# Twelve-stage network of gated feed-forward blocks and attention and convolution mixers

A Trainium2 kernel in raw Bass, and a series of changes to it. Each change is traced through the code, then its result is given.

Twelve stages are either feed-forward blocks of 22 weight triples or mixers that project, attend or convolve, and project back. The sync queue streams triples into the four slots of `ring`; `ring_load` counts arrivals per slot, and `triple_used` lets a load reuse a slot. In a feed-forward stage the tensor engine fills the two banks of `pw`, the scalar engine applies Silu, the vector engine writes `act_in`, and the tensor engine accumulates the result in `acc`. A loop of five passes with four triples each carries most of this, and some stages also sum modulation groups inside it. Semaphores order every exchange between the engines and the DMA queues.

## The inputs

The reference program's inputs, by name, type and shape:

~~~text
x: float32 [1, 256, 1024]
c: float32 [1, 1024]
rel_table: float32 [32, 8]
norm_g: float32 [2, 3, 1024]
w_mod: float32 [2, 1024, 9216]
b_mod: float32 [2, 9216]
w_in: float32 [2, 1024, 2304]
w_out: float32 [2, 1024, 1024]
ffn_w1: float32 [2, 2, 1024, 2752]
ffn_w3: float32 [2, 2, 1024, 2752]
ffn_w2: float32 [2, 2, 2752, 1024]
a_qk_g: float32 [1, 2, 64]
a_sink: float32 [1, 8]
b_conv_w: float32 [1, 3, 512]
b_conv_b: float32 [1, 512]
c_qk_g: float32 [1, 2, 64]
d_conv_w: float32 [1, 3, 1536]
d_conv_b: float32 [1, 1536]
d_f_w1: float32 [1, 33, 64]
d_f_b1: float32 [1, 64]
d_f_w2: float32 [1, 64, 64]
d_f_b2: float32 [1, 64]
d_f_w3: float32 [1, 64, 64]
d_f_b3: float32 [1, 64]
d_f_w4: float32 [1, 64, 1024]
d_f_freq: float32 [1, 64]
d_skip: float32 [1, 512]
norm_g_2: float32 [2, 3, 1024]
final_g_2: float32 [1024]
rel_bias_table_2: float32 [32, 16]
ffn_w1_2: float32 [2, 2, 1024, 2816]
ffn_w3_2: float32 [2, 2, 1024, 2816]
ffn_w2_2: float32 [2, 2, 2816, 1024]
hyb_w_in_2: float32 [1, 1024, 2856]
hyb_cq_g_2: float32 [1, 256]
hyb_wq_b_2: float32 [1, 256, 512]
hyb_wq_idx_2: float32 [1, 256, 256]
hyb_w_out_2: float32 [1, 1024, 1024]
swa_w_in_2: float32 [1, 1024, 1280]
swa_sinks_2: float32 [1, 16]
swa_w_out_2: float32 [1, 1024, 1024]
~~~

## The kernel

This version passes the check below. Parts that the changes do not touch are left out, as marked.

~~~python
import math
from contextlib import ExitStack
import numpy as np
import concourse.bass as bass
from concourse import mybir
F32 = mybir.dt.float32
BF16 = mybir.dt.bfloat16
ALU = mybir.AluOpType
ACT = mybir.ActivationFunctionType
AX = mybir.AxisListType
P = 128
D = 1024
KD = D // P
S = 256
TT = S // P
NFF = 22
FPAD = NFF * P
HD = 64
EPS = 1e-6
NEG = -1e30
TAKEN = -3e38
SCALE = HD ** -0.5
IDX_SCALE = 32 ** -0.5 * 8 ** -0.5
TOPK = 64
RING = 4
LOOPS = 5
PER = 4
NMOD = 18
MOD0 = 3
MAGIC = 1.5 * 2.0 ** 23
TWO_PI_HI = 6.28125
TWO_PI_LO = 2 * math.pi - 6.28125
assert 1 + LOOPS * PER + 1 == NFF and PER % RING == 0
PAR = dict(cT=8, bmod=144, ng1=48, ng2=48, fg=8, aqg=2, cqg=2, bcw=12, bcb=4, dcw=36, dcb=12, skip=4,
           hcq=2, sinkA=8, sinkC=16, fw1=64, fw2=64, fw3=64, fw4=1024, fb=3, ff=1, tab1=8, tab2=16)
CST = dict(ident=128, anti=128, ones=128, blk=128, rot=128, cos=256, sin=256, C=512, S=512, Ci=512,
           Si=512, causal=512)
CST0 = dict(zT=256, oh=2048, decay=1024)
def offsets(widths):
    at, out = 0, {}
    for name, w in widths.items():
        out[name] = (at, w)
        at += w
    return out, at
PAR_AT, PAR_W = offsets(PAR)
CST_AT, CST_W = offsets(CST)
CST0_AT, CST0_W = offsets(CST0)
STAGES = [("ffn", 66), ("ab", 26), ("ffn", 66), ("ffn", 66), ("cd", 26), ("ffn", 66),
          ("ffn", 66), ("hy", 33), ("ffn", 66), ("ffn", 66), ("sw", 18), ("ffn", 66)]
FIRST = []
# ... lines 51 to 54 left out
NT = _n
def attention_heads(kind):
    if kind in ("ab", "cd"):
        return [(c, a, 4, 5, (c + 4 * a) if kind == "ab" else None, False,
                 (c + 4 * a) if kind == "ab" else None, c) for c in range(4) for a in range(2)]
    if kind == "hyA":
        return [(c, a, 4 + c, 8 + c, 2 * c + a, False, None, c) for c in range(4) for a in range(2)]
    if kind == "hyB":
        return [(c, a, 14 + c, 18 + c, 8 + 2 * c + a, True, None, 4 + c) for c in range(4) for a in range(2)]
    return [(c, a, 8, 9, c + 8 * a, False, 8 + c + 8 * a, c) for c in range(8) for a in range(2)]
MIXERS = {
# ... lines 66 to 71 left out
def build(nc, stream, wmod, par, cst, cst0, xT, out):
    scratch = nc.dram_tensor("bias_rows", (4, 16, 512), F32)
    with ExitStack() as ctx:
        def sb(name, shape, dt=F32):
            return ctx.enter_context(nc.sbuf_tensor(name, shape, dt))
        def sem(name):
            return ctx.enter_context(nc.semaphore(name))
# ... lines 79 to 101 left out
        KR = sb("KR", [P, TT, 512])
        KI = sb("KI", [P, TT, 512])
# ... lines 104 to 121 left out
        YR = wide[:, 4096:5120].rearrange("p (t c) -> p t c", t=TT)
        YN = wide[:, 5120:6144].rearrange("p (t c) -> p t c", t=TT)
# ... lines 124 to 126 left out
        def fh(l):
            return spare[0:64, 2048 + l * S:2048 + (l + 1) * S]
        def ft(i):
            return spare[0:64, 4864 + i * S:4864 + (i + 1) * S]
        acc = ctx.enter_context(nc.psum_tensor("acc", [P, 4 * 512], F32))
        pw = [ctx.enter_context(nc.psum_tensor(f"pw{i}", [P, 512], F32)) for i in range(2)]
        pmod = ctx.enter_context(nc.psum_tensor("pmod", [P, 512], F32))
        pssq = ctx.enter_context(nc.psum_tensor("pssq", [P, 512], F32))
        def sink_col(i):
            o = PAR_AT["sinkA"][0]
            return par_s[:, o + i:o + i + 1]
        def pa(name, i=0, w=1, rows=P):
            o, _ = PAR_AT[name]
            return par_s[0:rows, o + i:o + i + w]
        def cs(name, i=0, w=None, rows=P):
            o, full = CST_AT[name]
            return cst_s[0:rows, o + i:o + i + (full if w is None else w)]
        def c0(name, i=0, w=None, rows=P):
            o, full = CST0_AT[name]
            return cst0_s[0:rows, o + i:o + i + (full if w is None else w)]
# ... lines 147 to 156 left out
        filt_mm, filt_dve, filt_act = sem("filt_mm"), sem("filt_dve"), sem("filt_act")
        rows_ready, rows_saved, bias_in = sem("rows_ready"), sem("rows_saved"), sem("bias_in")
        sq_ready, ssq_ready, xn_ready, h_ready = sem("sq_ready"), sem("ssq_ready"), sem("xn_ready"), sem("h_ready")
        gu_ready, silu_done, act_ready = sem("gu_ready"), sem("silu_done"), sem("act_ready")
        x_updated = sem("x_updated")
        proj_mm, proj_evac = sem("proj_mm"), sem("proj_evac")
        mix_mm, mix_dve, mix_act = sem("mix_mm"), sem("mix_dve"), sem("mix_act")
        qk_ready, mask_ready = sem("qk_ready"), sem("mask_ready")
        scores_ready, nb_ready, exp_done, p_ready = sem("scores_ready"), sem("nb_ready"), sem("exp_done"), sem("p_ready")
        pT_ready, ptb_ready, pv_done, o_evac = sem("pT_ready"), sem("ptb_ready"), sem("pv_done"), sem("o_evac")
# ... lines 167 to 171 left out
        for i, (kind, _) in enumerate(STAGES):
            if kind == "ffn":
                ffn_no[i] = nf
                nf += 1
            else:
                proj_no[i], head_no[i] = np_, nh
                np_ += MIXERS[kind]["chunks"]
                nh += len(MIXERS[kind]["heads"])
        NSTAGE = len(STAGES)
        STAGE_OF = {kind: i for i, (kind, _) in enumerate(STAGES)}
        AFTER = [FIRST[i] + -(-blocks // 3) for i, (_, blocks) in enumerate(STAGES)]
        BIAS_IN = {"ab": 16, "hy": 48, "sw": 64}
        ROOT = {"filter": 1}
        for i, (kind, _) in enumerate(STAGES):
            ROOT["norm", i] = len(ROOT) + 1
            if kind in ("ab", "cd", "hy"):
                ROOT[kind] = len(ROOT) + 1
        ROOT["norm", NSTAGE] = len(ROOT) + 1
        MOD_STEP = [(0, 1, 2), (3, 4, 5), (6, 7), ()]
        def with_mod(i):
            return ffn_no[i] * LOOPS + MOD0 < NMOD
        block = ctx.enter_context(nc.Block())
        @block.sync
        def _(sp):
            sp.dma_start(par_s[:], par).then_inc(par_in, 16)
            sp.dma_start(cst0_s, cst0).then_inc(cst0_in, 16)
            sp.dma_start(cst_s[:], cst).then_inc(cst_in, 16)
            sp.dma_start(x[:], xT).then_inc(x_in, 16)
            def load_mod(g, k):
                if not isinstance(g, int) or g:
                    sp.wait_ge(mod_used, (g - 1) * KD + k + 1)
                src = wmod[g, k] if isinstance(g, int) else wmod[bass.ds(g, 1), k].rearrange("a p n -> p (a n)")
                sp.dma_start(modw[:, k, :], src).then_inc(mod_load[k], 16)
            def load_triple(t, slot):
                if not isinstance(t, int) or t >= RING:
                    sp.wait_ge(triple_used, t - (RING - 1))
                src = stream[t] if isinstance(t, int) else stream[bass.ds(t, 1)].rearrange("a p n -> p (a n)")
                sp.dma_start(ring[:, slot].rearrange("p b n -> p (b n)"), src).then_inc(ring_load[slot], 16)
            for g in range(MOD0):
                for k in range(KD):
                    load_mod(g, k)
            for i, (kind, blocks) in enumerate(STAGES):
                if kind != "ffn":
                    for t in range(FIRST[i], AFTER[i]):
                        load_triple(t, t % RING)
                    continue
                def steps(it):
                    for s in range(PER):
                        load_triple(it * PER + (FIRST[i] + 1 + s), (FIRST[i] + 1 + s) % RING)
                        if with_mod(i):
                            for k in MOD_STEP[s]:
                                load_mod(it + (MOD0 + LOOPS * ffn_no[i]), k)
                load_triple(FIRST[i], FIRST[i] % RING)
                if i == 0:
                    steps(0)
                with sp.Fori(int(i == 0), LOOPS) as it:
                    steps(it)
                load_triple(AFTER[i] - 1, (AFTER[i] - 1) % RING)
            sp.wait_ge(h_ready, KD * (NSTAGE + 1))
            sp.dma_start(out, h[:]).then_inc(out_saved, 16)
            sp.wait_ge(out_saved, 16)
        @block.gpsimd
        def _(pool):
            nc.gpsimd.memset(zeros[:], 0.0).then_inc(zeros_set, 1)
            pool.wait_ge(rows_ready, 4)
            for which, n in enumerate((8, 8, 8, 16)):
                pool.dma_start(scratch[which, 0:n, :], f_rows[0:n, which, :]).then_inc(rows_saved, 16)
            pool.wait_ge(rows_saved, 64)
            for sets, before in (([(0, 0, 8)], None), ([(1, 0, 8), (2, 8, 8)], "ab"), ([(3, 0, 16)], "hy")):
                if before is None:
                    pool.wait_ge(filt_mm, 5)
                    pool.wait_ge(filt_dve, 4)
                else:
                    pool.wait_ge(scores_ready, head_no[STAGE_OF[before]] + len(MIXERS[before]["heads"]))
                for which, at, count in sets:
# ... lines 247 to 251 left out
        def _(pe):
            mm = nc.tensor.matmul
            def await_triple(t, it=None):
                n = 16 * (t // RING + 1)
                pe.wait_ge(ring_load[t % RING], n if it is None else it * 16 + n)
            def filter_network():
                pe.wait_ge(par_in, 16)
# ... lines 259 to 279 left out
            def spectrum(a, b):
                for c, src in enumerate((a, b)):
                    for jt in range(TT):
                        for tt in range(TT):
                            m = mm(acc[:, (2 * c + jt) * 512:(2 * c + jt + 1) * 512],
                                   cs("CS"[c], tt * 256 + jt * P, P), src[:, tt, :], start=(tt == 0), stop=(tt == TT - 1))
                return m
            def mod_sum(g):
                pe.wait_ge(mod_used, (g + 1) * KD)
                if not isinstance(g, int) or g:
                    pe.wait_ge(mod_done, g)
                for j in range(KD):
                    m = mm(pmod[:, j:j + 1], macc[:, j * P:(j + 1) * P], cs("ones", 0, 1), start=True, stop=True)
                m.then_inc(mod_mm, 1)
            def sumsq(n):
                for k in range(KD):
                    pe.wait_ge(sq_ready, KD * n + k + 1)
                    m = mm(pssq[:, 0:S], cs("ones"), sq[:, k, :], start=(k == 0), stop=(k == KD - 1))
                m.then_inc(ssq_ready, 1)
            def ffn(i):
                f0, t0 = ffn_no[i] * NFF, FIRST[i]
                def up(j, it=None):
                    off = 0 if it is None else it * PER
                    await_triple(t0 + j, it)
                    if j:
                        pe.wait_ge(act_ready, off + (f0 + j - 1))
                    for b in range(2):
                        w = ring[:, (t0 + j) % RING, b, :].rearrange("p (k n) -> p k n", n=P)
                        for k in range(KD):
                            if j == 0 and b == 0:
                                pe.wait_ge(h_ready, KD * i + k + 1)
                            m = mm(pw[j % 2][:, b * S:(b + 1) * S], w[:, k, :], h[:, k, :],
                                   start=(b == 0 and k == 0), stop=(k == KD - 1), skip_group_check=True)
                    m.then_inc(gu_ready, 1)
                def down(j, it=None):
                    off = 0 if it is None else it * PER
                    pe.wait_ge(act_ready, off + (f0 + j + 1))
                    for k in range(KD):
                        m = mm(accv[:, k, :], ring[:, (t0 + j) % RING, 2, k * P:(k + 1) * P], act_in[:, j % 2, :],
                               start=False, stop=(it is None and j == NFF - 1), skip_group_check=True)
                    m.then_inc(triple_used, 1)
                for b in range(4):
                    mm(acc[:, b * 512:(b + 1) * 512], zeros[:, 0:P], zeros[:], start=True, stop=False,
                       skip_group_check=True)
                up(0)
                with pe.Fori(0, LOOPS) as it:
                    for s in range(PER):
                        up(1 + s, it)
                        if s == PER - 1 and with_mod(i):
                            mod_sum(it + (MOD0 + LOOPS * ffn_no[i]))
                        down(s, it)
                up(NFF - 1)
                down(NFF - 2)
                down(NFF - 1)
            def project(i, kind):
                n0, m0 = proj_no[i], MIXERS[kind]
                for c in range(m0["chunks"]):
                    t = FIRST[i] + c // 3
                    if c % 3 == 0:
                        await_triple(t)
                    if c >= 2:
                        pe.wait_ge(proj_evac, n0 + c - 1)
                    w = ring[:, t % RING, c % 3, :].rearrange("p (k n) -> p k n", n=P)
                    bank = pw[c % 2]
                    def first_of_next():
                        if c and c % 3 == 0:
                            m.then_inc(triple_used, 1)
                    if c in m0["values"]:
                        for tt in range(TT):
                            for k in range(KD):
                                m = mm(bank[:, tt * P:(tt + 1) * P], h[:, k, tt * P:(tt + 1) * P], w[:, k, :],
                                       start=(tt == 0 and k == 0), stop=(k == KD - 1), skip_group_check=True)
                                if tt == k == 0:
                                    first_of_next()
                    else:
                        for k in range(KD):
                            if c == 0:
                                pe.wait_ge(h_ready, KD * i + k + 1)
                            m = mm(bank[:, 0:S], w[:, k, :], h[:, k, :], start=(k == 0), stop=(k == KD - 1))
                            if k == 0:
                                first_of_next()
                    m.then_inc(proj_mm, 1)
            def attention(i, kind):
                heads = MIXERS[kind]["heads"]
                pe.wait_ge(proj_evac, proj_no[i] + MIXERS[kind]["chunks"])
                if kind in ("ab", "cd"):
                    pe.wait_ge(qk_ready, 1 if kind == "ab" else 3)
                if kind in BIAS_IN:
                    pe.wait_ge(bias_in, BIAS_IN[kind])
                def scores(n):
                    qc, a, kc, vc, bias, masked, _, oc = heads[n]
                    g = head_no[i] + n
                    src = qb if masked else proj
                    if masked:
                        pe.wait_ge(mask_ready, 1)
                    if g >= 2:
                        pe.wait_ge(exp_done, g - 1)
                    for tt in range(TT):
                        o = pw[g % 2][:, tt * S:(tt + 1) * S]
                        m = mm(o, src[64 * a:64 * a + 64, qc, tt * P:(tt + 1) * P], proj[64 * a:64 * a + 64, kc, :],
                               start=(tt == 0), stop=(bias is None), skip_group_check=True)
                        if bias is not None:
                            m = mm(o, cs("anti"), biasT[:, bias, (1 - tt) * P:(1 - tt) * P + S], start=False,
                                   stop=not masked, skip_group_check=True)
                        if masked:
                            m = mm(o, cs("ident"), msk[:, tt, :], start=False, stop=True, skip_group_check=True)
                    m.then_inc(scores_ready, 1)
                def turn(n):
                    g = head_no[i] + n
                    pe.wait_ge(p_ready, g + 1)
                    if g >= 2:
                        pe.wait_ge(ptb_ready, g - 1)
                    for kt in range(TT):
                        for tt in range(TT):
                            o = (g % 2) * 512 + kt * S + tt * P
                            m = nc.tensor.transpose(acc[:, o:o + P], prob[:, g % 2, tt, kt * P:(kt + 1) * P], cs("ident"))
                    m.then_inc(pT_ready, 1)
                def values(n):
                    qc, a, kc, vc, bias, masked, _, oc = heads[n]
                    g = head_no[i] + n
                    pe.wait_ge(ptb_ready, g + 1)
                    if a == 0 and g // 2 >= 2:
                        pe.wait_ge(o_evac, g // 2 - 1)
                    o = 1024 + (g // 2 % 2) * 512
                    for kt in range(TT):
                        m = mm(acc[64 * a:64 * a + 64, o:o + S], proj[:, vc, kt * P + 64 * a:kt * P + 64 * a + 64],
                               probT[:, g % 2, kt * S:(kt + 1) * S], start=(kt == 0), stop=(kt == TT - 1))
                    m.then_inc(pv_done, 1)
# ... lines 408 to 414 left out
            def project_out(i, kind):
                lead = STAGES[i][1] - KD
                pe.wait_ge(o_evac, (head_no[i] + len(MIXERS[kind]["heads"])) // 2)
                for j in range(KD):
                    c = lead + j
                    t = FIRST[i] + c // 3
                    await_triple(t)
                    w = ring[:, t % RING, c % 3, :].rearrange("p (k n) -> p k n", n=P)
# ... lines 423 to 427 left out
            def head_norms(step):
                pe.wait_ge(mix_dve, step)
                for c in range(5):
                    m = mm(accv[:, c, :], cs("blk"), sqh[:, c, :], start=(c % 2 == 0), stop=True, skip_group_check=True)
                    if c == 0:
                        m.then_inc(triple_used, 1)
                m.then_inc(mix_mm, 1)
# ... lines 435 to 489 left out
            for i, (kind, blocks) in enumerate(STAGES):
# ... lines 491 to 494 left out
                project(i, kind)
                if kind == "ab":
                    head_norms(1)
                if kind == "cd":
# ... lines 499 to 510 left out
        def _(act):
            fn = nc.scalar.activation
            act.wait_ge(par_in, 16)
            fn(cond[:], pa("cT", 0, KD), ACT.Silu).then_inc(cond_done, 1)
            for which, n in enumerate((8, 8, 8, 16)):
                act.wait_ge(filt_mm, which + 1)
                fn(f_rows[0:n, which, :], acc[0:n, which * 512:(which + 1) * 512], ACT.Copy, scale=8.0).then_inc(rows_ready, 1)
            for l in range(3):
                act.wait_ge(filt_dve, l + 1)
                fn(fh(l), ft(0), ACT.Sin).then_inc(filt_act, 1)
            def root(what, t):
                act.wait_ge(recip_ready, ROOT[what])
                fn(t, t, ACT.Sqrt).then_inc(root_ready, 1)
            root("filter", norm_c)
            def shift_and_scale(n):
                root(("norm", n), rs[:])
                for k in range(KD):
                    act.wait_ge(xn_ready, KD * n + k + 1)
                    if n < 6:
                        ins = fn(h[:, k, :], h[:, k, :], ACT.Identity, scale=ada[:, 0, k:k + 1], bias=ada[:, 1, k:k + 1])
                    else:
                        g = pa("ng2", (n - 6) * KD + k) if n < NSTAGE else pa("fg", k)
                        ins = fn(h[:, k, :], h[:, k, :], ACT.Copy, scale=g)
                    ins.then_inc(h_ready, 1)
            def silu(f, j, it=None):
                off = 0 if it is None else it * PER
                act.wait_ge(gu_ready, off + (f * NFF + j + 1))
                fn(sig[:, j % 2, :], pw[j % 2][:, 0:S], ACT.Silu).then_inc(silu_done, 1)
            for i, (kind, blocks) in enumerate(STAGES):
                shift_and_scale(i)
                if kind == "ffn":
                    silu(ffn_no[i], 0)
                    with act.Fori(0, LOOPS) as it:
                        for s in range(PER):
                            silu(ffn_no[i], 1 + s, it)
                    silu(ffn_no[i], NFF - 1)
                    continue
                if kind == "ab":
                    act.wait_ge(rows_saved, 64)
                for c in range(MIXERS[kind]["chunks"]):
                    act.wait_ge(proj_mm, proj_no[i] + c + 1)
                    fn(proj[:, c, :], pw[c % 2][:, 0:S], ACT.Copy).then_inc(proj_evac, 1)
                if kind in ("ab", "cd"):
                    root(kind, sqh[:, 0:5, :])
                if kind == "cd":
                    act.wait_ge(mix_mm, 4)
                    fn(ztok.rearrange("p t c -> p (t c)"), acc[:, 0:1024], ACT.Copy).then_inc(mix_act, 1)
                if kind == "hy":
                    root("hy", rs[:])
                    act.wait_ge(mix_mm, 8)
                    fn(qb[:].rearrange("p c s -> p (c s)"), acc[:, 1024:2048], ACT.Copy)
                    fn(proj[:, 12:14, :].rearrange("p c s -> p (c s)"), acc[:, 0:512], ACT.Copy)
                    fn(widx[:].rearrange("p t e -> p (t e)"), pssq[:, 0:16], ACT.Copy, scale=IDX_SCALE).then_inc(mix_act, 1)
                    for r in range(4):
                        act.wait_ge(mix_mm, 9 + r)
                        if r >= 2:
                            act.wait_ge(mix_dve, 8 + r - 2)
                        fn(relu[:, r % 2], acc[:].rearrange("p (b s) -> p b s", b=4)[:, :, 0:S], ACT.Relu).then_inc(mix_act, 1)
                heads = MIXERS[kind]["heads"]
                for n in range(len(heads) + 1):
                    g = head_no[i] + n
                    if n < len(heads):
                        sink = heads[n][6]
                        act.wait_ge(nb_ready, g + 1)
                        if g >= 2:
                            act.wait_ge(pT_ready, g - 1)
                        for tt in range(TT):
                            ins = fn(prob[:, g % 2, tt, :], pw[g % 2][:, tt * S:(tt + 1) * S], ACT.Exp, scale=SCALE,
                                     bias=nbias[:, g % 2, tt:tt + 1], accum_out=den[:, g % 2, tt:tt + 1])
                        if sink is not None:
                            ins = fn(esink[:, g % 2, :], nbias[:, g % 2, :], ACT.Exp, bias=sink_col(sink))
                        ins.then_inc(exp_done, 1)
                    if n >= 1:
                        act.wait_ge(pT_ready, g)
                        if g >= 3:
                            act.wait_ge(pv_done, g - 2)
                        b = (g - 1) % 2
                        fn(probT[:, b, :], acc[:, b * 512:(b + 1) * 512], ACT.Copy).then_inc(ptb_ready, 1)
            shift_and_scale(NSTAGE)
        @block.vector
        def _(dve):
            v = nc.vector
            steps = [0]
            def done(ins):
                steps[0] += 1
                ins.then_inc(dve_step, 1)
                dve.wait_ge(dve_step, steps[0])
            def rsqrt(what, dst, src, scale):
                done(v.tensor_scalar(dst, src, scale, EPS, ALU.mult, ALU.add))
                v.reciprocal(dst, dst).then_inc(recip_ready, 1)
                dve.wait_ge(root_ready, ROOT[what])
            dve.wait_ge(par_in, 16)
            done(v.tensor_scalar(neg_sink[:], par_s[:, PAR_AT["sinkA"][0]:PAR_AT["sinkA"][0] + 24], -1.0, None, ALU.mult))
            def filter_network():
                for l in range(3):
# ... lines 606 to 610 left out
                    done(v.scalar_tensor_tensor(ft(2), ft(1), -TWO_PI_LO, ft(2), ALU.mult, ALU.add))
                    v.tensor_scalar(ft(0), ft(2), 3.1415925, -3.1415925, ALU.min, ALU.max).then_inc(filt_dve, 1)
                dve.wait_ge(cst0_in, 16)
                for d in range(2):
# ... lines 615 to 618 left out
                done(ins)
                done(v.memset(f_taps[0:1, 1, 0, :], 0.0))
                taps = f_taps.rearrange("p d t c -> p (d t) c")
                v.tensor_tensor(f_sq, taps, taps, ALU.mult).then_inc(filt_dve, 1)
# ... lines 623 to 627 left out
                for jt in range(TT):
                    v.tensor_tensor(KR[:, jt, :], acc[:, jt * 512:(jt + 1) * 512], norm_c, ALU.mult)
                    ins = v.tensor_tensor(KI[:, jt, :], acc[:, (2 + jt) * 512:(3 + jt) * 512], norm_c, ALU.mult)
                done(ins)
            def mod_block(g, k):
                dve.wait_ge(mod_load[k], (g + 1) * 16)
                if k == 0:
                    ins = v.tensor_scalar(macc[:], modw[:, 0, :], cond[:, 0:1], None, ALU.mult)
                else:
                    dve.wait_ge(mod_used, g * KD + k)
                    ins = v.scalar_tensor_tensor(macc[:], modw[:, k, :], cond[:, k:k + 1], macc[:], ALU.mult, ALU.add)
                ins.then_inc(mod_used, 1)
            def mod_finish(g):
                dve.wait_ge(mod_mm, g + 1)
                o = PAR_AT["bmod"][0]
                if isinstance(g, int):
                    dst, bias = modT[:, g, :], par_s[:, o + g * KD:o + (g + 1) * KD]
                else:
                    dst = modT[:, bass.ds(g, 1), :].rearrange("p a k -> p (a k)")
                    bias = par_s[:, bass.ds(g * KD + o, KD)]
                v.tensor_tensor(dst, pmod[:, 0:KD], bias, ALU.add).then_inc(mod_done, 1)
# ... lines 649 to 659 left out
                dve.wait_ge(ssq_ready, n + 1)
                rsqrt(("norm", n), rs[:], pssq[:, 0:S], 1.0 / D)
                for k in range(KD):
                    v.tensor_tensor(h[:, k, :], x[:, k, :], rs[:], ALU.mult).then_inc(xn_ready, 1)
            def residual(i):
                if i < 6:
                    dve.wait_ge(mod_done, 3 * i + 3)
                    done(v.tensor_scalar(ada[:, 2, :], modT[:, 3 * i + 2, :], 1.0 if i % 3 == 1 else 0.5, None, ALU.mult))
                dve.wait_ge(triple_used, AFTER[i])
                for k in range(KD):
                    gate = ada[:, 2, k:k + 1] if i < 6 else (1.0 if i % 3 == 1 else 0.5)
                    v.scalar_tensor_tensor(x[:, k, :], accv[:, k, :], gate, x[:, k, :], ALU.mult, ALU.add).then_inc(x_updated, 1)
            def ffn(i):
                f0, t0 = ffn_no[i] * NFF, FIRST[i]
                def gated(j, it=None):
                    off = 0 if it is None else it * PER
                    dve.wait_ge(silu_done, off + (f0 + j + 1))
                    if j:
                        dve.wait_ge(triple_used, off + (t0 + j - 1))
                    v.tensor_tensor(act_in[:, j % 2, :], sig[:, j % 2, :], pw[j % 2][:, S:2 * S], ALU.mult).then_inc(act_ready, 1)
                gated(0)
                with dve.Fori(0, LOOPS) as it:
                    for s in range(PER):
                        gated(1 + s, it)
                        if with_mod(i):
                            for k in MOD_STEP[s]:
                                mod_block(it + (MOD0 + LOOPS * ffn_no[i]), k)
                            if s == PER - 1:
                                mod_finish(it + (MOD0 + LOOPS * ffn_no[i]))
                gated(NFF - 1)
            def head_norms(i, kind, step):
                dve.wait_ge(proj_evac, proj_no[i] + 5)
                v.tensor_tensor(sqh[:, 0:5, :], proj[:, 0:5, :], proj[:, 0:5, :], ALU.mult).then_inc(mix_dve, 1)
                dve.wait_ge(mix_mm, step)
                r = sqh[:, 0:5, :]
                rsqrt(kind, r, accv[:, 0:5, :], 1.0 / HD)
                g = "aqg" if kind == "ab" else "cqg"
                v.scalar_tensor_tensor(proj[:, 0:4, :], proj[:, 0:4, :], pa(g, 0), r[:, 0:4, :], ALU.mult, ALU.mult)
                return v.scalar_tensor_tensor(proj[:, 4, :], proj[:, 4, :], pa(g, 1), r[:, 4, :], ALU.mult, ALU.mult)
            def rope():
                dve.wait_ge(mix_mm, 3)
                for c in range(5):
                    v.tensor_tensor(sqh[:, c, :], accv[:, c, :], cs("sin"), ALU.mult)
                    ins = v.tensor_tensor(proj[:, c, :], proj[:, c, :], cs("cos"), ALU.mult)
                done(ins)
                v.tensor_tensor(proj[:, 0:5, :], proj[:, 0:5, :], sqh[:, 0:5, :], ALU.add).then_inc(qk_ready, 1)
            def short_conv(dst, src, w, b, n):
                for c in range(n):
                    ins = v.tensor_scalar(dst[:, c, :], src[:, c, :], pa(w, n + c), pa(b, c), ALU.mult, ALU.add)
                done(ins)
                for c in range(n):
                    ins = v.scalar_tensor_tensor(dst[:, c, 1:S], src[:, c, 0:S - 1], pa(w, c), dst[:, c, 1:S], ALU.mult, ALU.add)
                done(ins)
                for c in range(n):
                    ins = v.scalar_tensor_tensor(dst[:, c, 0:S - 1], src[:, c, 1:S], pa(w, 2 * n + c), dst[:, c, 0:S - 1],
                                                 ALU.mult, ALU.add)
                done(ins)
            def gated_conv(i):
                dve.wait_ge(proj_evac, proj_no[i] + 18)
                done(v.tensor_tensor(zc[:], proj[:, 10:14, :], proj[:, 14:18, :], ALU.mult))
                short_conv(oT[:, 4:8, :], zc, "bcw", "bcb", 4)
                done(v.tensor_tensor(oT[:, 4:8, :], oT[:, 4:8, :], proj[:, 6:10, :], ALU.mult))
            def hyena(i):
                dve.wait_ge(proj_evac, proj_no[i] + 18)
                short_conv(ucv, proj[:, 6:18, :], "dcw", "dcb", 12)
                v.tensor_tensor(zc[:], ucv[:, 4:8, :], ucv[:, 8:12, :], ALU.mult).then_inc(mix_dve, 1)
                dve.wait_ge(mix_mm, 5)
                UR = acc[:, 0:1024].rearrange("p (t c) -> p t c", t=TT)
                UI = acc[:, 1024:2048].rearrange("p (t c) -> p t c", t=TT)
                v.tensor_tensor(YR, UR, KR[:], ALU.mult)
                done(v.tensor_tensor(ytmp, UI, KI[:], ALU.mult))
                done(v.tensor_tensor(YR, YR, ytmp, ALU.add))
                v.tensor_tensor(YN, UI, KR[:], ALU.mult)
                done(v.tensor_tensor(ytmp, UR, KI[:], ALU.mult))
                v.tensor_tensor(YN, YN, ytmp, ALU.subtract).then_inc(mix_dve, 1)
                dve.wait_ge(mix_mm, 6)
                for c in range(4):
                    ins = v.scalar_tensor_tensor(oT[:, 4 + c, :], zc[:, c, :], pa("skip", c),
                                                 pw[c // 2][:, (c % 2) * S:(c % 2 + 1) * S], ALU.mult, ALU.add)
                ins.then_inc(qk_ready, 1)
                dve.wait_ge(qk_ready, 3)
                done(v.tensor_tensor(oT[:, 4:8, :], oT[:, 4:8, :], ucv[:, 0:4, :], ALU.mult))
            def topk(i):
                dve.wait_ge(proj_evac, proj_no[i] + 14)
                v.tensor_tensor(sqh[:, 0:2, :], proj[:, 12:14, :], proj[:, 12:14, :], ALU.mult).then_inc(mix_dve, 1)
                dve.wait_ge(mix_mm, 7)
                rsqrt("hy", rs[:], accv[:, 0, :], 1.0 / 256)
                for k in range(2):
                    ins = v.scalar_tensor_tensor(proj[:, 12 + k, :], proj[:, 12 + k, :], pa("hcq", k), rs[:], ALU.mult, ALU.mult)
                ins.then_inc(mix_dve, 1)
                done(v.tensor_copy(msk[:].rearrange("p t s -> p (t s)"), cs("causal")))
                for r in range(4):
                    tt, hc = r // 2, r % 2
                    dve.wait_ge(mix_act, 3 + r)
                    for b in range(4):
                        ins = v.scalar_tensor_tensor(msk[:, tt, :], relu[:, r % 2, b, :], widx[:, tt, 4 * hc + b:4 * hc + b + 1],
                                                     msk[:, tt, :], ALU.mult, ALU.add)
                        if b < 3:
                            done(ins)
                    ins.then_inc(mix_dve, 1)
                    dve.wait_ge(mix_dve, 8 + r)
                for n in range(TOPK // 8):
                    for tt in range(TT):
                        ins = v.max(top8[:, tt, :], msk[:, tt, :])
                    done(ins)
                    for tt in range(TT):
                        ins = v.match_replace(msk[:, tt, :], top8[:, tt, :], msk[:, tt, :], TAKEN)
                    done(ins)
                v.tensor_scalar(msk[:], msk[:], 0.5 * TAKEN, 8 * NEG, ALU.is_gt, ALU.mult).then_inc(mask_ready, 1)
            def attention(i, kind):
                heads = MIXERS[kind]["heads"]
                def row_max(n):
                    g, sink = head_no[i] + n, heads[n][6]
                    b = g % 2
                    dve.wait_ge(scores_ready, g + 1)
                    done(v.tensor_reduce(mx[:, b, :], pw[b][:].rearrange("p (t s) -> p t s", s=S), AX.X, ALU.max))
                    if sink is None:
                        ins = v.tensor_scalar(nbias[:, b, :], mx[:, b, :], -SCALE, None, ALU.mult)
                    else:
                        ins = v.tensor_scalar(nbias[:, b, :], mx[:, b, :], -SCALE, neg_sink[:, sink:sink + 1], ALU.mult, ALU.min)
                    ins.then_inc(nb_ready, 1)
                def normalise(n):
                    g, sink = head_no[i] + n, heads[n][6]
                    b = g % 2
                    dve.wait_ge(exp_done, g + 1)
                    if sink is not None:
                        done(v.tensor_tensor(den[:, b, :], den[:, b, :], esink[:, b, :], ALU.add))
                    done(v.reciprocal(den[:, b, :], den[:, b, :]))
                    for tt in range(TT):
                        ins = v.tensor_scalar(prob[:, b, tt, :], prob[:, b, tt, :], den[:, b, tt:tt + 1], None, ALU.mult)
                    ins.then_inc(p_ready, 1)
# ... lines 791 to 809 left out
            for i, (kind, blocks) in enumerate(STAGES):
# ... lines 811 to 813 left out
                else:
                    if kind == "ab":
                        head_norms(i, kind, 1).then_inc(qk_ready, 1)
                        gated_conv(i)
                    if kind == "cd":
# ... lines 819 to 830 left out
    def put(dst, at, name, value):
        o, w = at[name]
        dst[:value.shape[0], o:o + value.shape[1]] = value
# ... lines 834 to 863 left out
    def bucket(n, exact, top, span):
        large = exact + (np.log(np.maximum(n, 1).astype(f) / f(exact)) / f(math.log(span)) * f(top - exact)).astype(np.int32)
        return np.where(n < exact, n, np.minimum(large, top - 1))
# ... lines 867 to 884 left out
    def put(name, value):
        o, w = PAR_AT[name]
        value = np.asarray(value, f)
        assert value.shape[1] == w, (name, value.shape)
        par[:value.shape[0], o:o + w] = value
    def cols(m):
        m = np.asarray(m, f)
        m = m.reshape(-1, m.shape[-1] // P, P)
        return m.transpose(2, 0, 1).reshape(P, -1)
# ... lines 894 to 922 left out
    def tiles(w):
        n = w.shape[1] // P
        return w.reshape(KD, P, n, P).transpose(2, 1, 0, 3).reshape(n, P, D)
    def ffn(t, w1, w3, w2):
        for b, w in enumerate((w1, w3)):
            full = np.zeros((D, FPAD), f)
            full[:, :w.shape[1]] = w
            blocks[t:t + NFF, b] = tiles(full)
        full = np.zeros((FPAD, D), f)
        full[:w2.shape[0]] = w2
        blocks[t:t + NFF, 2] = full.reshape(NFF, P, D)
    def halves(n):
        return [c + half * n // 2 for c in range(n // 2) for half in range(2)]
    def heads(w, axis, n):
        shape = list(w.shape)
        shape[axis:axis + 1] = [n, HD]
        return np.take(w.reshape(shape), halves(n), axis=axis).reshape(w.shape)
# ... lines 940 to 971 left out
def kernel(**inputs):
# ... lines 973 to 982 left out
    args = [nc.dram_tensor(name, arr.shape, F32, kind="ExternalInput").ap() for name, arr in arrays.items()]
    out = nc.dram_tensor("out", (P, KD, S), F32, kind="ExternalOutput").ap()
# ... lines 985 to 989 left out
~~~

## The check

Each version is built for the chip and then run in the instruction-level simulator with its race detector on. The run must end, and the outputs must be finite and agree with the reference within bounds. A version can fail by a data race (a PSUM bank conflict among them), a semaphore race, a deadlock, NaN or inf, wrong values, a read of memory that it has not written, or a refusal by the build. The simulator fills memory that was never written with NaN and refuses most reads of bytes that still belong to an earlier tile.

## Change 1, to the kernel above

~~~diff
--- before.py
+++ after.py
@@ -210,23 +210,28 @@
             for g in range(MOD0):
                 for k in range(KD):
                     load_mod(g, k)
+            for t in range(RING):
+                load_triple(t, t)
             for i, (kind, blocks) in enumerate(STAGES):
+                t0 = FIRST[i] + RING if i == 0 else max(FIRST[i], RING)
                 if kind != "ffn":
                     for t in range(FIRST[i], AFTER[i]):
                         load_triple(t, t % RING)
                     continue
-                def steps(it):
+                if i:
+                    load_triple(FIRST[i], FIRST[i] % RING)
+                    first, loops = FIRST[i] + 1, LOOPS
+                else:
+                    first, loops = RING, LOOPS
+                with sp.Fori(0, loops) as it:
                     for s in range(PER):
-                        load_triple(it * PER + (FIRST[i] + 1 + s), (FIRST[i] + 1 + s) % RING)
+                        if i or s < PER:
+                            load_triple(it * PER + (first + s), (first + s) % RING)
                         if with_mod(i):
                             for k in MOD_STEP[s]:
                                 load_mod(it + (MOD0 + LOOPS * ffn_no[i]), k)
-                load_triple(FIRST[i], FIRST[i] % RING)
-                if i == 0:
-                    steps(0)
-                with sp.Fori(int(i == 0), LOOPS) as it:
-                    steps(it)
-                load_triple(AFTER[i] - 1, (AFTER[i] - 1) % RING)
+                for t in range(first + LOOPS * PER, AFTER[i]):
+                    load_triple(t, t % RING)
             sp.wait_ge(h_ready, KD * (NSTAGE + 1))
             sp.dma_start(out, h[:]).then_inc(out_saved, 16)
             sp.wait_ge(out_saved, 16)
~~~

The change loads the first `RING` triples before the stage loop and rewrites the sync queue's feed-forward loads, with stage 0's loop starting at triple `RING`. Two things are to be checked: whether every triple enters `ring` exactly once across the boundary between stages 0 and 1, and whether each `load_mod` is issued without a `triple_used` wait that depends on the `mod_sum` it feeds.

Stage 0's loop has `first = RING` and runs five passes of four, so it loads triples 4 to 23. Stage 0 has 66 blocks, so `AFTER[0]` is 22, and stage 1's `range(FIRST[i], AFTER[i])` loads 22 and 23 again. Both loads of 23 wait for `triple_used` 20, which says nothing about the first copy having landed.

Triple 22 escapes. The loads for k = 6 and 7 follow it, and the Trainium skill, "DMA: Bandwidth & Descriptors", states that a semaphore increment lands after an engine's earlier writes; `mod_sum(7)` needs those loads before `down` raises `triple_used` to 20. Behind 23 stands no such load, as `MOD_STEP[3]` is empty. Two unordered writes meet in `ring[:, 3]`. Their bytes agree, but `ring_load[3]` then reaches 112, which `await_triple(27)` takes for triple 27: real harm, met later.

The `load_mod` calls of a pass follow waits for 4·it + 1 to 4·it + 3. The first `down` behind `mod_sum` is the one that makes 4·it + 4, so no circle forms.

Verdict: it fails with a data race.

Result: the version failed with a data race.

~~~text
RaceCondition: Single-core race (core 0)
WRITE(ring) without proper synchronization with prior op WRITE(ring) that updates ring_load3 to 96, but this WRITE only waited on ring_load3 >= 80. Both are SDMA packets (numbered per (queue, engine) ring, over the whole run, in the order their producers registered them): prior is packets on HWDGE queue of SP (qSPDynamicHW) engines 0,1,2,3,4,5,6,7,8,9,10,11,12,13,14,15 (#91 on engine 0); current is packets on HWDGE queue of SP (qSPDynamicHW) engines 0,1,2,3,4,5,6,7,8,9,10,11,12,13,14,15 (#93 on engine 0): same ring (engine 0), but no packet from #91 up to (not including) #93 carries DMB or WB, [cut]
[cut]
~~~

## Change 2, to the kernel above

~~~diff
--- before.py
+++ after.py
@@ -299,9 +299,9 @@
             def ffn(i):
                 f0, t0 = ffn_no[i] * NFF, FIRST[i]
                 def up(j, it=None):
-                    off = 0 if it is None else it * PER
+                    off = (it or 0) * PER if it is None or isinstance(it, int) else it * PER
                     await_triple(t0 + j, it)
-                    if j:
+                    if f0 + j > 1 or not isinstance(off, int):
                         pe.wait_ge(act_ready, off + (f0 + j - 1))
                     for b in range(2):
                         w = ring[:, (t0 + j) % RING, b, :].rearrange("p (k n) -> p k n", n=P)
~~~

The change rewrites how the tensor engine's `up` forms `off` and makes its `act_ready` wait depend on `f0 + j` and the type of `off` instead of `j`. Two things are to be checked: whether every `up` that refills a bank of `pw` still follows the `gated` that last read it, and whether the wait added at `j == 0` in later stages can always be met.

`up(j)` fills `pw[j % 2]`, which `up(j - 2)` filled before. `silu` reads its first half and `gated(j - 2)` its second. That `gated` waits for `silu_done` and then raises `act_ready` to f0 + j - 1, exactly the count `up(j)` awaits. Inside `pe.Fori` the variable `it` is no integer, so `off` is `it * PER` and `not isinstance(off, int)` keeps the wait for all 20 calls. Outside it, `up(21)` has f0 + j of at least 21 and waits for f0 + 20. `up(0)` of stage 0 has 0 > 1, which is false, so it takes no wait, as under `if j`.

In a later feed-forward stage f0 is 22, 44 and so on, and `up(0)` now waits for f0 - 1. `act_ready` rises 22 times per such stage. The preceding feed-forward stage ended on this same tensor queue with `down(NFF - 1)`, which waited for its own f0 plus 22, the new f0. For f0 = 22 the added wait asks for 21 after 22 has been seen. It can never park the queue.

Verdict: it passes the check.

Result: the version passed the check.

## Change 3, on top of change 2

~~~diff
--- before.py
+++ after.py
@@ -224,8 +224,11 @@
                 load_triple(FIRST[i], FIRST[i] % RING)
                 if i == 0:
                     steps(0)
-                with sp.Fori(int(i == 0), LOOPS) as it:
-                    steps(it)
+                    with sp.Fori(0, LOOPS - 1) as it:
+                        steps(it + 1)
+                else:
+                    with sp.Fori(0, LOOPS) as it:
+                        steps(it)
                 load_triple(AFTER[i] - 1, (AFTER[i] - 1) % RING)
             sp.wait_ge(h_ready, KD * (NSTAGE + 1))
             sp.dma_start(out, h[:]).then_inc(out_saved, 16)
@@ -312,7 +315,7 @@
                                    start=(b == 0 and k == 0), stop=(k == KD - 1), skip_group_check=True)
                     m.then_inc(gu_ready, 1)
                 def down(j, it=None):
-                    off = 0 if it is None else it * PER
+                    off = (it or 0) * PER if it is None or isinstance(it, int) else it * PER
                     pe.wait_ge(act_ready, off + (f0 + j + 1))
                     for k in range(KD):
                         m = mm(accv[:, k, :], ring[:, (t0 + j) % RING, 2, k * P:(k + 1) * P], act_in[:, j % 2, :],
@@ -322,12 +325,19 @@
                     mm(acc[:, b * 512:(b + 1) * 512], zeros[:, 0:P], zeros[:], start=True, stop=False,
                        skip_group_check=True)
                 up(0)
-                with pe.Fori(0, LOOPS) as it:
+                def steps(it):
                     for s in range(PER):
                         up(1 + s, it)
                         if s == PER - 1 and with_mod(i):
                             mod_sum(it + (MOD0 + LOOPS * ffn_no[i]))
                         down(s, it)
+                if i == 0:
+                    steps(0)
+                    with pe.Fori(0, LOOPS - 1) as it:
+                        steps(it + 1)
+                else:
+                    with pe.Fori(0, LOOPS) as it:
+                        steps(it)
                 up(NFF - 1)
                 down(NFF - 2)
                 down(NFF - 1)
@@ -672,13 +682,13 @@
             def ffn(i):
                 f0, t0 = ffn_no[i] * NFF, FIRST[i]
                 def gated(j, it=None):
-                    off = 0 if it is None else it * PER
+                    off = (it or 0) * PER if it is None or isinstance(it, int) else it * PER
                     dve.wait_ge(silu_done, off + (f0 + j + 1))
-                    if j:
+                    if t0 + j > 1 or not isinstance(off, int):
                         dve.wait_ge(triple_used, off + (t0 + j - 1))
                     v.tensor_tensor(act_in[:, j % 2, :], sig[:, j % 2, :], pw[j % 2][:, S:2 * S], ALU.mult).then_inc(act_ready, 1)
                 gated(0)
-                with dve.Fori(0, LOOPS) as it:
+                def steps(it):
                     for s in range(PER):
                         gated(1 + s, it)
                         if with_mod(i):
@@ -686,6 +696,13 @@
                                 mod_block(it + (MOD0 + LOOPS * ffn_no[i]), k)
                             if s == PER - 1:
                                 mod_finish(it + (MOD0 + LOOPS * ffn_no[i]))
+                if i == 0:
+                    steps(0)
+                    with dve.Fori(0, LOOPS - 1) as it:
+                        steps(it + 1)
+                else:
+                    with dve.Fori(0, LOOPS) as it:
+                        steps(it)
                 gated(NFF - 1)
             def head_norms(i, kind, step):
                 dve.wait_ge(proj_evac, proj_no[i] + 5)
~~~

The change peels stage 0's first loop pass on the tensor and vector queues, as the sync queue already did, runs the rest on all three from zero with `it + 1`, and rewrites the wait condition in `gated`. Two things are to be checked: whether the peeled queues keep the same triples, modulation groups and semaphore counts as the unpeeled `silu` loop, and whether each `gated` overwrites `act_in` only after the `down` that last read it.

On the sync queue stage 0 ran `steps(0)` and then `it` from 1 to 4; `it + 1` over four trips gives the same values. On the tensor and vector queues one peeled pass plus four makes five, matching the scalar engine's `Fori(0, LOOPS)`: `gu_ready` and `silu_done` both rise 1 + 20 + 1 = 22 times. In the peeled pass `it` is 0, so `off` is 0 and `await_triple` adds 0. `up(1)` merely drops a wait for 0, and `up(2)` to `up(4)` wait for 1 to 3. `mod_sum(3)` awaits `mod_used` 32 and `mod_done` 3, as at `it` = 0.

`gated(j)` overwrites `act_in[:, j % 2]`, last read by `down(j - 2)`, which raises `triple_used` to t0 + j - 1, the count awaited. In stage 0 `gated(0)` and `gated(1)` skip the wait, and no earlier `down` reads the half that either one writes. In later stages `gated(0)` asks for t0 - 1. Its `h` comes from an `x` that `residual` updated only after `triple_used` reached the previous stage's `AFTER[i]`, which is t0, so the wait is already met.

Verdict: it passes the check.

Result: the version passed the check.

## Change 4, to the kernel above

~~~diff
--- before.py
+++ after.py
@@ -363,7 +363,7 @@
                 heads = MIXERS[kind]["heads"]
                 pe.wait_ge(proj_evac, proj_no[i] + MIXERS[kind]["chunks"])
                 if kind in ("ab", "cd"):
-                    pe.wait_ge(qk_ready, 1 if kind == "ab" else 3)
+                    pe.wait_ge(qk_ready, 1 if kind == "ab" else 2)
                 if kind in BIAS_IN:
                     pe.wait_ge(bias_in, BIAS_IN[kind])
                 def scores(n):
~~~

The change lowers the `qk_ready` count that the tensor engine awaits before the attention of stage `cd` from 3 to 2. Two things are to be checked: whether a count of 2 means that `rope` has finished writing the `proj` chunks that `scores` reads, and whether `scores` writes the banks of `pw` only after `hyena` has read them.

`qk_ready` is raised three times: by `head_norms` in stage `ab`, by the last `tensor_tensor` of `rope`, and by `hyena`. `hyena` waits for 3 right after its own increment, so `rope` supplies the second. That instruction writes `proj[:, 0:5, :]`, and `scores` in `cd` reads queries from chunks 0 to 3 and keys from chunk 4. A count of 2 covers those writes.

The last loop of `hyena` waits for `mix_mm` 6 and reads `pw[c // 2]`. The matmuls behind that 6 precede `attention`, whose old wait for 3 could be met only after them. Head 0 of `cd` has g = 8 and writes `pw[0]`. Its `exp_done` wait for 7 was met by the eight heads of `ab`, so nothing holds the tensor engine until `hyena` has read. `scores` can overwrite the convolution result in `pw[0]` before or during the read. The Trainium skill, "PSUM — Partial Sum Buffer", states that two engines on one bank and quadrant collide without arbitration, so a chip is harmed too.

Verdict: it fails with a data race.

Result: the version failed with a data race.

~~~text
PsumBankConflict: PSUM bank conflict (core 0): DVE READ(pw0) and the earlier PE WRITE(pw0) both use PSUM bank 4, partitions 0-31, and nothing orders them: the earlier instruction is PE instruction #2300 and engine DVE is only synchronized with PE instructions through #2298. Two engines may not access one 2048-byte PSUM bank within the same 32-partition quadrant at the same time, reads included and whether or not their bytes overlap (here partitions 0-127 on PE and 0-127 on DVE): the bank is one single-ported RAM per partition and the hardware does not arbitrate. On trn2 the NEFF runs to completion and NRT reports TRAINIUM_NC_ERROR_TYPE_PSUM_COLLISION (NRT_EXEC_COMPLETED_WITH_ERR, code 1004), a colliding read can return corrupted data and a colliding Activation or DVE write is mostly dropped; measured for every pairing of a PE write, an Activation read or write and a DVE read or write in one block, clean across quadrants and across banks. Order the two with a semaphore wait, or put them on different banks. (neuron-cc's scheduler fences such pairs, in a pass concourse does not run; Tile serializes the accesses to each PSUM bank.)
[cut]
~~~
